# A change to a kernel

A Trainium2 kernel in raw Bass. Each change is traced through the code before it is run; then its result is given, and at the end why.

## The inputs

From the reference program:

~~~python
D_MODEL = 2048
BATCH = 1
SEQ = 256
DEPTH = 1
CHUNK = 64
N_META = 16
Q_BLOCK = 128
N_BRANCH = 2
BRANCH_WIDTH = D_MODEL // 2
HD_A = 128
H_A = BRANCH_WIDTH // HD_A
KV_A = H_A // 2
ROT_A = HD_A // 4
H_IDX = D_MODEL // 128
D_IDX = 64
ROT_IDX = D_IDX // 4
TOPK_MAX = 256
DK_B = 128
H_B = BRANCH_WIDTH // DK_B
DV_B = BRANCH_WIDTH // H_B
ROPE_THETA = 500000.0
EPS = 1e-6
SPLIT_SIZES = (H_A * HD_A, KV_A * HD_A, KV_A * HD_A, BRANCH_WIDTH,
               H_IDX * D_IDX, D_IDX, H_IDX,
               H_B * DK_B, H_B * DK_B, H_B * DV_B, BRANCH_WIDTH,
               N_BRANCH * D_MODEL)
N_IN = sum(SPLIT_SIZES)
GRID_W = 64
HEAD_DIM = 128
N_Q_HEADS = 8
N_KV_HEADS = 2
Q_PER_KV = N_Q_HEADS // N_KV_HEADS
ATTN_W = N_Q_HEADS * HEAD_DIM
KV_W = N_KV_HEADS * HEAD_DIM
ROPE_THETA_2 = 10000.0
HYENA_W = D_MODEL - ATTN_W
HYENA_GROUPS = 8
HYENA_ORDER = 2
SHORT_TAPS = 3
FILTER_EMB = 33
FILTER_HIDDEN = 64
DECAY_TARGET = 1e-2
FAST_DECAY_PCT = 0.3
def setup_inputs(seed=0):
    out = dict(first_inputs(seed))
    for name, value in second_inputs(seed + 1).items():
        if name != "x":
            out[name + "_2"] = value
    return out
def setup_inputs(seed=0):
    import zlib
    import numpy as np
    out = dict(_drawn_inputs(seed))
    spreads = {}
    factors = {'hgrn_lb_logits': 8.0,
     'norm_g': 3.246,
     'q_norm_g': 8.0,
     'k_norm_g': 8.0,
     'idx_k_norm_g': 5.973,
     'hgrn_out_norm_g': 17.35,
     'b_gate_2': 64.0,
     'hy_conv_b_2': 52.792,
     'flt_b1_2': 64.0,
     'flt_b2_2': 64.0,
     'flt_b3_2': 64.0,
     'flt_freq_2': 64.0,
     'q_norm_g_2': 37.091,
     'k_norm_g_2': 28.661,
     'mix_norm_g_2': 2.901,
     'flt_w1_2': 8.0,
     'flt_w2_2': 8.0,
     'flt_w3_2': 8.0,
     'flt_w4_2': 8.0,
     'ffn_norm_g_2': 8.0}
    for name, (base, spread) in spreads.items():
        noise = np.random.default_rng([zlib.crc32(name.encode()), seed]).standard_normal(out[name].shape)
        drawn = base * np.exp(spread * noise) if base else spread * noise
        out[name] = __import__('jax').numpy.asarray(drawn.astype(out[name].dtype))
    for name, factor in factors.items():
        out[name] = (out[name] * factor).astype(out[name].dtype)
    return out
~~~

## The kernel

This version passes the check below. Parts that the changes do not touch are left out, as marked.

~~~python
import math
from contextlib import ExitStack
import numpy as np
import concourse.bass as bass
from concourse import mybir
F32 = mybir.dt.float32
F32R = mybir.dt.float32r
I32 = mybir.dt.int32
ALU = mybir.AluOpType
ACT = mybir.ActivationFunctionType
AX_X = mybir.AxisListType.X
P = 128
D = 2048
T = 256
NT = T // P
META = 16
TM = META + T
KT = D // P
W = 512
EPS = 1e-6
BW = D // 2
BKT = BW // P
HA, KVA, HD = 8, 4, 128
HI, DI = 16, 64
TOPK = 64
CHUNK = 64
# ... lines 27 to 33 stand in the diff
HQ2, HKV2 = 8, 2
U_W = 3 * BW
PROJ2_W = U_W + BW + 2 * HKV2 * HD
FEATS, HID = 33, 64
# ... lines 38 to 45 left out
def hybrid_layers(nc, a, out):
    ctx = ExitStack()
    with ctx:
        base = 4224
        spot = [base]
        def at(name, shape, dt, offset):
            return nc.alloc_sbuf_tensor_at(name, shape, dt, offset=offset)
        def place(name, shape, dt=F32):
            t = at(name, shape, dt, spot[0])
            spot[0] += -(-4 * int(np.prod(shape[1:])) // 32) * 32
            return t
        raw = place("raw", [P, 4, 4, W])
# ... lines 58 to 60 left out
        h_hi = place("h_hi", [P, KT, TM], F32R)
        h_lo = place("h_lo", [P, KT, TM], F32R)
        x1_at = spot[0]
        x1 = place("x1", [P, NT, D])
        ident = place("ident", [P, P])
        vec_a = place("vec_a", [P, 96])
# ... lines 67 to 69 left out
        g_k = place("g_k", [P, HD])
        g_i = place("g_i", [P, DI])
        g_o = place("g_o", [P, HD])
        g_q2 = place("g_q2", [P, HD])
# ... lines 74 to 81 stand in the diff
        ones = place("ones", [P, 1])
        ms = place("ms", [P, 16])
        rt = place("rt", [P, 16])
        rs = place("rs", [P, 16])
# ... lines 86 to 96 left out
        KB = 1024
        y0 = d0 + 56 * KB
        assert y0 + 32 * KB <= nc.sbuf_usable_end, (y0 + 32 * KB, nc.sbuf_usable_end)
        y_hi = at("y_hi", [P, 2, BKT, T], F32R, y0)
        y_lo = at("y_lo", [P, 2, BKT, T], F32R, y0 + 16 * KB)
# ... lines 102 to 107 stand in the diff
        xm = at("xm", [META, D], F32, d0 + 16 * KB)
        junk = at("junk", [P, D], F32, d0 + 32 * KB)
# ... lines 110 to 113 left out
        sq = at("sq", [P, W], F32, d0)
# ... lines 115 to 120 left out
        qb = at("qb", [P, NT, BW], F32, d0 + 46 * KB)
        qa = at("qa", [P, NT, HA * HD], F32, d0 + 22 * KB)
        oa = at("oa", [P, NT, HA * HD], F32, d0 + 22 * KB)
        ka = at("ka", [P, NT, KVA * HD], F32, d0 + 38 * KB)
# ... lines 125 to 134 stand in the diff
        qit = at("qit", [P, HI // 2, T], F32, a0 + 14 * KB)
        kit = at("kit", [P, TM], F32, a0 + 22 * KB)
        wi = at("wi", [P, NT, HI], F32, a0 + 24 * KB + 512)
# ... lines 138 to 163 left out
        f_arg = at("f_arg", [P, P], F32, d0)
# ... lines 165 to 167 left out
        f_h = at("f_h", [P, P], F32, d0 + 2048)
        f_w2 = at("f_w2", [P, P], F32, d0 + 2560)
        f_w3 = at("f_w3", [P, P], F32, d0 + 3072)
        f_w4 = at("f_w4", [P, 2 * BW], F32, d0 + 4 * KB)
# ... lines 172 to 206 left out
        ps = [ctx.enter_context(nc.psum_tensor(f"ps{i}", [P, W], F32)) for i in range(8)]
        def sem(name):
            return ctx.enter_context(nc.semaphore(name))
# ... lines 210 to 218 left out
        kw_done = sem("kw_done")
        kw_lo_kept = sem("kw_lo_kept")
# ... lines 221 to 227 stand in the diff
        split_hi = sem("split_hi")
        split_lo = sem("split_lo")
        half_done = sem("half_done")
        chunk_kept = sem("chunk_kept")
        vec_turned = sem("vec_turned")
# ... lines 233 to 239 left out
        h_lo_kept = sem("h_lo_kept")
# ... lines 241 to 261 left out
        idx_prod = sem("idx_prod")
        idx_relu = sem("idx_relu")
# ... lines 264 to 309 left out
        f_out = sem("f_out")
        f_taps = sem("f_taps")
        f_banks = sem("f_banks")
# ... lines 313 to 345 left out
        w_in, w_branch, w_out = a["w_in"][0], a["w_branch"][0], a["w_out"][0]
        CHUNKS = [(C_QI, W, 0), (C_QI + W, W, 0), (C_QA, W, 0), (C_QA + W, W, 0),
# ... lines 348 to 350 left out
        CHUNK_OF = {c[0]: n for n, c in enumerate(CHUNKS)}
# ... lines 352 to 365 left out
        N_PROJ = Q_P1
# ... lines 367 to 382 stand in the diff
        QT_BANK = [5, 5, 5, 2]
        KA_AT = 8 * CHUNK_OF[C_KA] + KEEP + 2
# ... lines 385 to 403 left out
        TAPS_AT = [8 * Q_OUT1 + 4, 8 * Q_OUT1 + 7]
# ... lines 405 to 407 left out
        OUT_BANK, SPEC_BANK = [2, 5, 6, 7], [5, 6, 7]
# ... lines 409 to 428 left out
        def turned_operand(e):
            def part(w):
# ... lines 431 to 434 left out
        def unit_heads_before(u):
            return sum(len(heads) for _b, heads in IDX_UNITS[:u])
        def tile_rows(w, r0, rows, cols):
            return w[r0:r0 + rows, cols].rearrange("(k p) n -> p k n", p=P)
# ... lines 439 to 445 stand in the diff
                if not first:
                    sp.wait_ge(split_lo, 8 * q + 2 * s - 6)
                dst = raw[:, s, :, 0:width]
                if len(src.shape) == 2:
                    dst = dst.rearrange("p k n -> p (k n)")
                sp.dma_start(dst, src).then_inc(raw_in[s], 16)
            def load_cols(q, w, cols, width=W, first=False):
                for s in range(4):
                    load_unit(q, s, tile_rows(w, s * W, W, cols), width, first)
            def load_branches(q, w0, w1, cols):
                for s in range(4):
                    load_unit(q, s, tile_rows((w0, w1)[s // 2], (s % 2) * W, W, cols))
# ... lines 458 to 468 stand in the diff
            for q, (c0, width, _m) in enumerate(CHUNKS):
                if q:
                    load_cols(q, w_in, slice(c0, c0 + width), width)
# ... lines 472 to 476 left out
            sp.wait_ge(sg_used, 4)
            sp.dma_start(x1[:, :, :], a["x"][0].rearrange("(b p) d -> p b d", p=P)).then_inc(x1_in, 16)
            for j in range(4):
                load_cols(Q_OUT1 + j, w_out, slice(j * W, (j + 1) * W))
            def load_gates(c):
                if c >= 2:
                    sp.wait_ge(gate_biased, c - 1)
# ... lines 484 to 507 left out
            for j in range(4):
                for b in range(NT):
                    sp.wait_ge(final_ready, NT * j + b + 1)
                    sp.dma_start(out[b * P:(b + 1) * P, j * W:(j + 1) * W],
                                 x1[:, b, j * W:(j + 1) * W]).then_inc(out_sem, 16)
            sp.wait_ge(out_sem, 16 * 4 * NT)
        @block.gpsimd
        def _(pool):
            steps = [0]
            def link(ins, before=0):
                steps[0] += 1
                ins.then_inc(gp_step, 1)
                pool.wait_ge(gp_step, before + steps[0])
            const_loads = [
# ... lines 522 to 524 left out
                (stage_a[64:72, :], a["hy_bias_2"].rearrange("o (k p) -> (o k) p", p=P)),
                (stage_a[72:96, :], a["hy_conv_b_2"].rearrange("o (k p) -> (o k) p", p=P)),
# ... lines 527 to 534 stand in the diff
                (g_i[:, :], a["idx_k_norm_g"].broadcast_to([P, DI])),
                (g_o[:, :], a["hgrn_out_norm_g"].broadcast_to([P, HD])),
                (g_q2[:, :], a["q_norm_g_2"].broadcast_to([P, HD])),
                (g_k2[:, :], a["k_norm_g_2"].broadcast_to([P, HD])),
            ]
            for half in range(2):
                lo, hi = HID * half, HID * half + HID
                const_loads.append((stage_c[0:FEATS, lo:hi], a["flt_w1_2"][0]))
                for i, n in enumerate(("flt_b1_2", "flt_b2_2", "flt_b3_2", "flt_freq_2")):
# ... lines 544 to 550 stand in the diff
            pool.wait_ge(vec_kept, 4)
            link(pool.tensor_copy(w1_hi[:, 0:FEATS], vec_c[:, 0:FEATS]))
            link(pool.tensor_tensor(w1_lo[:, :], vec_c[:, 0:FEATS], w1_hi[:, 0:FEATS].bitcast(F32), ALU.subtract))
            first = steps[0]
            per_group = 3 + 3 * 17
            with pool.Fori(0, FEATS // 3) as g:
# ... lines 557 to 566 left out
                for k in range(3):
                    zw, zh, zl = (zf[:, k, i, :] for i in range(3))
                    ww, wh, wl = (w1g[:, i, k:k + 1].broadcast_to([P, P]) for i in range(3))
                    prod, rest, part, total, shift, lost, lost2 = (gp[n][:, :] for n in names)
# ... lines 571 to 581 left out
            pool.memset(gp["part"][:, :], 0.0).then_inc(feat_ready, 1)
        @block.scalar
# ... lines 584 to 590 stand in the diff
                ins.then_inc(act_step, 1)
                act.wait_ge(act_step, steps[0])
            def split_half(q, h, width=W, first=False):
                if first and h == 0:
                    act.wait_ge(raw_first, 16)
                elif h % 2 == 0 or (first and h == 1):
                    act.wait_ge(raw_in[h // 2], 16 * q + 16)
                if not (first and h < 4):
                    act.wait_ge(half_done, 8 * q + h - 3)
                act.activation(w_hi[:, h % 4, :, 0:width], raw[:, h // 2, 2 * (h % 2):2 * (h % 2) + 2, 0:width],
                               ACT.Copy).then_inc(split_hi, 1)
            n_roots = [0]
            def root(*shape):
                n_roots[0] += 1
                act.wait_ge(norm_ms, n_roots[0])
# ... lines 606 to 612 stand in the diff
            def keep_turned_hi(g):
                for e in range(4):
                    for w, (at_slot, bank) in enumerate(TURNS[e]):
                        if g == at_slot + 2:
# ... lines 617 to 620 left out
                            else:
                                for x in range(2):
                                    c = 16 * (1 + e // 2) + 2 * w + x
                                    ins = act.activation(dst[:, x, :], ps[bank][:, x * T:(x + 1) * T], ACT.Copy,
                                                         scale=vec_a[:, c:c + 1])
# ... lines 626 to 686 left out
            def attention_step(g):
# ... lines 688 to 731 left out
                for b in range(NT):
                    if g == ZA_AT + 2 * b:
                        act.wait_ge(chunk_kept, CHUNK_OF[C_ZA + W] + 1)
                        act.wait_ge(idx_prod, len(IDX_UNITS))
                        if b:
                            act.wait_ge(za_sig, 2 * b)
                        act.activation(silu_a[:, :], z[:, b, 0:BW], ACT.Sigmoid).then_inc(za_sig, 1)
                    if g == ZB_AT + 2 * b:
                        act.wait_ge(chunk_kept, CHUNK_OF[C_ZB + W] + 1)
# ... lines 741 to 743 left out
                        act.activation(silu_a[:, :], z[:, b, BW:D], ACT.Sigmoid).then_inc(zb_sig, 1)
            def hgrn_step(g, half):
                e = g - HG_AT[half]
                if e in (2, 4):
                    for i in (e - 2, e - 1):
# ... lines 749 to 754 left out
                        act.activation(forget[:, i, :], ps[6 + i % 2][:, 0:TM], ACT.Sigmoid).then_inc(fq_sig, 1)
# ... lines 756 to 774 left out
                    keep_bank(state[:, :, :].rearrange("p h n -> p (h n)"), 6).then_inc(st_kept, 1)
            def branch_step(g):
# ... lines 777 to 782 stand in the diff
                if g == KW_AT + 3:
                    act.wait_ge(kw_done, 1)
                    act.activation(kwt[:, :], ps[2][0:DI + HI, 0:TM], ACT.Copy).then_inc(kw_copied, 1)
# ... lines 786 to 793 stand in the diff
                                   accum_out=ms[0:p, i:i + 1]).then_inc(sumsq, 1)
# ... lines 795 to 797 left out
                if g == KWT_AT + 2:
# ... lines 799 to 812 stand in the diff
                for half in range(2):
                    hgrn_step(g, half)
            def keep_y_hi(g):
                for i, (at_slot, bank) in enumerate(YT):
# ... lines 817 to 830 left out
            def filter_step(g):
# ... lines 832 to 837 left out
                for half in range(2):
                    if g == FW_AT + 3 + 3 * half:
                        act.dma_start(f_w4[HID * half:HID * half + HID, :], a["flt_w4_2"][0]).then_inc(late_in, 16)
                    if g == FW_AT + 12 + 3 * half:
                        act.dma_start(decay[:, half, :], a["c_decay"][half * P:(half + 1) * P, :]).then_inc(late_in, 16)
                for i in range(3):
                    if g == SIN_AT[i]:
                        act.wait_ge(f_arg_ready, i + 1)
                        act.activation(f_h[:, :], f_r[:, :], ACT.Sin).then_inc(f_sin, 1)
# ... lines 847 to 855 left out
                if 0 <= i < 8:
                    act.wait_ge(f_spec, i + 1)
                    act.activation(filt[:, i % 2, i // 2, :], ps[SPEC_BANK[i % 3]][:, :],
                                   ACT.Copy).then_inc(f_done, 1)
# ... lines 860 to 1027 left out
        def _(dve):
            steps = [0]
            def link(ins):
                steps[0] += 1
                ins.then_inc(dve_step, 1)
                dve.wait_ge(dve_step, steps[0])
            def split_half(q, h, width=W):
                dve.wait_ge(split_hi, 8 * q + h + 1)
                dve.tensor_tensor(w_lo[:, h % 4, :, 0:width], raw[:, h // 2, 2 * (h % 2):2 * (h % 2) + 2, 0:width],
                                  w_hi[:, h % 4, :, 0:width].bitcast(F32), ALU.subtract).then_inc(split_lo, 1)
# ... lines 1038 to 1066 left out
            def stat_step(g):
                for n in range(2):
                    if g == STAT2_AT[n] + 1:
                        dve.wait_ge(sumsq, 5 + 2 * n)
# ... lines 1071 to 1084 stand in the diff
                scr = sq[0:p, 0:groups * d].rearrange("p (g d) -> p g d", d=d)
                link(dve.tensor_tensor(scr, x, x, ALU.mult))
                link(dve.tensor_reduce(ms[0:p, 0:groups], scr, AX_X, ALU.add))
                rstd(p, groups, d)
                link(dve.tensor_tensor(x, x, rs[0:p, 0:groups].unsqueeze(2).broadcast_to([p, groups, d]), ALU.mult))
                link(dve.tensor_tensor(x, x, gain[0:p, :].unsqueeze(1).broadcast_to([p, groups, d]), ALU.mult))
            def rotate(x1_, x2_, cos, sin, tmp, done=None):
                dve.tensor_tensor(tmp[0], x1_, cos, ALU.mult)
                dve.tensor_tensor(tmp[1], x2_, sin, ALU.mult)
                dve.tensor_tensor(tmp[2], x2_, cos, ALU.mult)
                link(dve.tensor_tensor(tmp[3], x1_, sin, ALU.mult))
                dve.tensor_tensor(x1_, tmp[0], tmp[1], ALU.subtract)
                ins = dve.tensor_tensor(x2_, tmp[2], tmp[3], ALU.add)
                if done is None:
                    link(ins)
                else:
                    ins.then_inc(done[0], 1)
                    dve.wait_ge(done[0], done[1])
            def rotate_heads(x, p, groups, half, tab, done=None):
                tmp = [sq[0:p, i * groups * half:(i + 1) * groups * half].rearrange("p (g d) -> p g d", d=half)
                       for i in range(4)]
                cos, sin = (tab[:, i, :].unsqueeze(1).broadcast_to([p, groups, half]) for i in range(2))
                rotate(x[:, :, 0:half], x[:, :, half:2 * half], cos, sin, tmp, done)
# ... lines 1108 to 1114 left out
                                                   ALU.mult, ALU.mult)
                link(ins)
# ... lines 1117 to 1145 stand in the diff
                            ins = dve.tensor_copy(qit[:, x:x + 2, :].rearrange("p h t -> p (h t)"), ps[6 + p][:, :])
                        ins.then_inc(qi_kept, 1)
                    for b in range(NT):
                        if g == QA_AT[i] + b:
# ... lines 1150 to 1166 left out
            def select_step(g):
                u = g - IDX_AT - 2
                if 0 <= u < len(IDX_UNITS):
                    b, heads = IDX_UNITS[u]
                    nk = TM - P if b == 0 else TM
                    dve.wait_ge(idx_relu, u + 1)
# ... lines 1173 to 1182 left out
                for b in range(NT):
                    nk = TM - P if b == 0 else TM
# ... lines 1185 to 1187 left out
                    if slot == 0:
                        dve.wait_ge(idx_acc, HI * (b + 1))
# ... lines 1190 to 1235 left out
            def hgrn_step(g, half):
# ... lines 1237 to 1290 left out
                if e == 0:
                    dve.tensor_tensor(klm[:, :, :], hkey[:, :, 0:META], back[:, :, 0:META], ALU.mult)
                    dve.tensor_tensor(kl[:, :, :], hkey[:, :, META:TM], back[:, :, META:TM], ALU.mult)
                    dve.tensor_tensor(ql[:, :, :], hq[:, :, :], forget[:, :, META:TM], ALU.mult).then_inc(kd_ready, 1)
# ... lines 1295 to 1307 left out
                if e == 9:
                    dve.wait_ge(squared, (3 + half + 1) * NT)
                    rstd(P, 8, HD)
                    for c in range(NT):
                        for i in range(4):
                            cols = slice((h0 + i) * HD, (h0 + i + 1) * HD)
                            zz = z[:, c, BW + (h0 + i) * HD:BW + (h0 + i + 1) * HD]
                            ins = dve.scalar_tensor_tensor(zz, qb[:, c, cols], rs[:, 4 * c + i:4 * c + i + 1], zz,
                                                           ALU.mult, ALU.mult)
                    ins.then_inc(y_ready, 1)
            def branch_step(g):
# ... lines 1319 to 1324 stand in the diff
                                      ALU.subtract).then_inc(kw_lo_kept, 1)
                if g == VEC_AT + 2:
                    for i, (bank, dst, first, n) in enumerate(((5, vec_a, KT, 96), (6, vec_b, 0, 72), (7, vec_c, 0, 37))):
# ... lines 1328 to 1332 left out
                if g == LB_AT:
# ... lines 1334 to 1336 left out
                    dve.tensor_tensor(lb[:, 2, :], vec_a[:, 56:64], lb[:, 0, :], ALU.subtract).then_inc(lb_diff, 1)
# ... lines 1338 to 1347 left out
            def keep_y_lo(g):
                for i, (at_slot, bank) in enumerate(YT):
                    if g == at_slot + 2:
                        dve.wait_ge(y_hi_kept, i + 1)
                        part = slice(2 * (i % 4), 2 * (i % 4) + 2)
                        dve.tensor_tensor(y_lo[:, i // 4, part, :].rearrange("p k t -> p (k t)"), ps[bank][:, :],
                                          y_hi[:, i // 4, part, :].rearrange("p k t -> p (k t)").bitcast(F32),
                                          ALU.subtract).then_inc(y_lo_kept, 1)
# ... lines 1356 to 1372 left out
            def residual(q0, j, n):
                dve.wait_ge(half_done, 8 * (q0 + j) + 8)
                for b in range(NT):
                    cols = x1[:, b, j * W:(j + 1) * W]
                    ins = dve.tensor_tensor(cols, cols, ps[3 * (n % 2) + b][:, :], ALU.add)
                ins.then_inc(x1_ready, 1)
            def sine_args(src, i):
# ... lines 1380 to 1392 left out
                dve.tensor_tensor(f_h[:, :], f_h[:, :], f_m[:, :], ALU.mult).then_inc(f_h_ready, 1)
                dve.wait_ge(f_h_ready, i + 1)
            def filter_step(g):
# ... lines 1396 to 1399 left out
                for i in range(3):
                    if g == SIN_AT[i]:
                        if i == 0:
                            dve.wait_ge(feat_ready, 1)
# ... lines 1404 to 1424 stand in the diff
                    dve.wait_ge(f_abs, 4)
# ... lines 1426 to 1428 left out
                if g == SUM_AT + 4:
                    dve.tensor_tensor(taps[:, 1, :, :], taps[:, 0, :, :], taps[:, 1, :, :], ALU.subtract).then_inc(f_ready, 1)
# ... lines 1431 to 1461 left out
            def rotate2(x, n_heads, b, done):
                for r in range(2):
                    n_t = n_heads * 32
                    tmp = [sq2[:, j * n_t:(j + 1) * n_t].rearrange("p (g d) -> p g d", d=32) for j in range(4)]
# ... lines 1466 to 1667 left out
        def _(pe):
# ... lines 1669 to 1702 left out
            def x1_tile(k, i):
                cols = slice(i * P, (i + 1) * P)
                return x1t[:, k // 4, 0, k % 4, cols], x1t[:, k // 4, 1, k % 4, cols]
            def chunk(q, halves, left, dsts, width=W, step=None, new=None, fresh=False):
                n = 2 * len(halves)
                for x, h in enumerate(halves):
# ... lines 1709 to 1712 left out
                    if isinstance(q, int) and q == 0:
                        pe.wait_ge(h_lo_kept, 2 * h + 2)
# ... lines 1715 to 1725 left out
            def h_tile(k, i):
                cols = slice(0, META) if i == 2 else slice(META + i * P, META + (i + 1) * P)
                return h_hi[:, k, cols], h_lo[:, k, cols]
            def warm(n):
# ... lines 1730 to 1747 stand in the diff
            for k in range(4):
                turn_h(k)
            warm(2)
# ... lines 1751 to 1763 stand in the diff
                        for i in range(4):
                            for b in range(NT):
                                c = (i % 2) * T + b * P
                                ins = pe.transpose(ps[6 + i // 2][:, c:c + P],
# ... lines 1768 to 1786 stand in the diff
                        if p:
                            pe.wait_ge(q_kept, p)
                        if QT_BANK[p] == 2:
                            pe.wait_ge(chunk_kept, CHUNK_OF[C_KA] + 1)
# ... lines 1791 to 1796 left out
                for h, at_slot in enumerate(KT_AT):
                    if g == at_slot:
# ... lines 1799 to 1802 left out
                        elif h < 3:
                            pe.wait_ge(idx_relu, len(IDX_UNITS))
# ... lines 1805 to 1812 left out
                if r == 0 and 0 <= i < NT * HA:
                    b, h = i // HA, i % HA
                    cols = slice((h // 2) * HD, (h // 2) * HD + HD)
# ... lines 1816 to 1831 left out
                if r == 0 and 0 <= i < NT * HA:
                    b, h = i // HA, i % HA
                    nk = TM - P if b == 0 else TM
# ... lines 1835 to 1842 left out
            def hgrn_step(g, half):
# ... lines 1844 to 1872 left out
                if e == 6 or (e >= 7 and (e - 7) % pitch == 0 and lev <= LEVELS):
# ... lines 1874 to 1877 left out
                    for c in range(NT):
                        if lev:
                            pe.wait_ge(level_kept, 2 * (L0 + lev - 1) + c + 1)
                        for i in range(4):
                            cols = slice(c * P, (c + 1) * P)
# ... lines 1883 to 1897 left out
                if e == 2:
                    pe.wait_ge(chunk_kept, CHUNK_OF[C_IB + half * W] + 1)
# ... lines 1900 to 1915 left out
            def y_step(g):
                for i, (at_slot, bank) in enumerate(YT):
                    if g == at_slot:
# ... lines 1919 to 1924 left out
                        if i in (4, 5):
                            pe.wait_ge(chunk_kept, N_PROJ)
# ... lines 1927 to 1935 left out
            def branch_step(g):
                y_step(g)
# ... lines 1938 to 1945 stand in the diff
                    ins.then_inc(kw_done, 1)
                if g == KWT_AT:
# ... lines 1948 to 1950 left out
                    for i in range(3):
                        cols = slice(0, META) if i == 2 else slice(META + i * P, META + (i + 1) * P)
# ... lines 1953 to 1955 left out
                if g == VEC_AT:
                    pe.wait_ge(consts_in, 16 * N_CONSTS)
                    for bank, src, n in ((5, stage_a, 96), (6, stage_b, 72), (7, stage_c, 37)):
                        pe.transpose(ps[bank][:, 0:n], src[:, :], ident[0:n, 0:n]).then_inc(vec_turned, 1)
# ... lines 1960 to 1962 left out
            for n, (c0, width, m) in enumerate(CHUNKS):
                if n >= 2:
                    pe.wait_ge(chunk_kept, n - 1)
# ... lines 1966 to 1976 left out
            def filter_step(g):
                for i, w in ((1, f_w2), (2, f_w3)):
                    if g == SIN_AT[i - 1] + 1:
# ... lines 1980 to 1996 stand in the diff
                    for i in range(BKT):
                        for b in range(NT):
                            ins = pe.matmul(ps[2][:, i:i + 1], absd[:, 0, b, i * P:(i + 1) * P], ones[:, :],
# ... lines 2000 to 2002 left out
                if 0 <= i < 8:
# ... lines 2004 to 2006 left out
                    part, m, c = i // 4, (i // 2) % 2, i % 2
                    cols = slice(c * W, (c + 1) * W)
# ... lines 2009 to 2013 left out
            def branches(q, n, first=False, step=None):
                for i in range(2):
# ... lines 2016 to 2018 left out
                    def y_tile(k, b):
                        cols = slice(b * P, (b + 1) * P)
# ... lines 2021 to 2240 left out
    at = np.arange(T, dtype=f)
# ... lines 2242 to 2281 left out
~~~

## The check

Each version is built for the chip and then run in the instruction-level simulator with its race detector on. The run must end, and the outputs must be finite and agree with the reference within bounds. A version can fail by a data race, a semaphore race, a deadlock, NaN or inf, wrong values, a read of memory that it has not written, or a refusal by the build. The simulator fills memory that was never written with NaN and refuses most reads of bytes that still belong to an earlier tile.

## Change 1, to the kernel above

~~~diff
--- before.py
+++ after.py
@@ -27,7 +27,7 @@
 ROT_A, ROT_I = HD // 4, DI // 4
 THETA_1, THETA_2 = 500000.0, 10000.0
 HB = 8
-N_FIRST, N_CONSTS = 3, 28
+N_FIRST, N_CONSTS = 2, 28
 LEVELS = 7
 C_QA, C_KA, C_VA, C_ZA, C_QI, C_KI = 0, 1024, 1536, 2048, 3072, 4096
 C_WI, C_QB, C_FB, C_IB, C_ZB, C_GATES = 4160, 4176, 5200, 6224, 7248, 8272
@@ -74,8 +74,7 @@
         g_k2 = place("g_k2", [P, HD])
         rope_a = place("rope_a", [P, NT, 2, ROT_A // 2])
         rope_am = place("rope_am", [META, 2, ROT_A // 2])
-        rope_i = place("rope_i", [P, NT, 2, ROT_I // 2])
-        rope_im = place("rope_im", [META, 2, ROT_I // 2])
+        rope_i = place("rope_i", [P, NT + 1, 2, ROT_I // 2])
         rope_2 = place("rope_2", [P, NT, 2, 2, 32])
         masks_at = spot[0]
         masks = place("masks", [P, LEVELS + 1, P], I32)
@@ -102,6 +101,7 @@
         kw_raw = at("kw_raw", [P, KT, DI + HI], F32, y0)
         kw_hi = at("kw_hi", [P, KT, DI + HI], F32R, y0 + 5 * KB)
         kw_lo = at("kw_lo", [P, KT, DI + HI], F32R, y0 + 10 * KB)
+        mg = at("mg", [P, KT, META], F32, y0 + 20 * KB)
         kwt = at("kwt", [DI + HI, TM], F32, y0 + 15 * KB)
         sqj = at("sqj", [P, P], F32, y0 + 31 * KB + 512)
         xt = at("xt", [P, NT, D], F32, d0)
@@ -125,10 +125,8 @@
         kam = at("kam", [META, KVA * HD], F32, d0 + 54 * KB)
         qi = at("qi", [P, NT, HI * DI], F32, d0 + 46 * KB)
         k0 = x1_at + 13 * KB
-        kiw = at("kiw", [P, NT, DI + HI], F32, k0)
-        kim = at("kim", [META, DI + HI], F32, k0 + 640)
-        ki2 = at("ki2", [P, NT, 2, DI], F32, k0 + 960)
-        ki2m = at("ki2m", [META, 2, DI], F32, k0 + 1984)
+        kiw = at("kiw", [P, NT + 1, DI + HI], F32, k0)
+        ki2 = at("ki2", [P, NT + 1, 2, DI], F32, k0 + 960)
         a0 = y0
         qt = at("qt", [P, HA, T], F32, a0)
         kt = at("kt", [P, KVA, TM], F32, a0 + 8 * KB)
@@ -221,7 +219,12 @@
         kw_hi_kept = sem("kw_hi_kept")
         kw_in = sem("kw_in")
         first_in = sem("first_in")
-        x_in = [sem(f"x_in{c}") for c in range(4)]
+        x_in = [sem(f"x_in{c}") for c in range(2)]
+        meta_in = sem("meta_in")
+        meta_turned = sem("meta_turned")
+        meta_scaled = sem("meta_scaled")
+        meta_hi_kept = sem("meta_hi_kept")
+        meta_lo_kept = sem("meta_lo_kept")
         raw_first = sem("raw_first")
         warm_ready = sem("warm_ready")
         raw_in = [sem(f"raw_in{s}") for s in range(4)]
@@ -367,16 +370,17 @@
         KEEP = 10
         LB_AT = 12
         VEC_AT = 8
+        META_AT = 6
         SQUARE_AT = [5, 7, 9]
         STAT_AT = 10
         KW_AT = 9
         KWT_AT = KW_AT + 4
         KI_AT = KWT_AT + 3
         KIT_AT = KI_AT + 4
-        QI_AT = [14, 8 * CHUNK_OF[C_QI + W] + KEEP + 1]
+        QI_AT = [13, 8 * CHUNK_OF[C_QI + W] + KEEP + 1]
         H_BANK = [2 + k % 6 for k in range(KT)]
-        IDX_AT = QI_AT[1] + 5
-        IDX_UNITS = [(0, list(range(e + 6 * u, min(e + 6 * u + 6, HI), 2))) for e in range(2) for u in range(3)] \
+        IDX_AT = QI_AT[1] + 7
+        IDX_UNITS = [(0, list(range(e + 6 * u, min(e + 6 * u + 6, HI), 2))) for u in range(3) for e in range(2)] \
             + [(1, [h]) for h in range(HI)]
         QA_AT = [8 * CHUNK_OF[C_QA + i * W] + KEEP + 2 for i in range(2)]
         QT_AT = [QA_AT[0] + 3, QA_AT[0] + 5, QA_AT[1] + 3, QA_AT[1] + 7]
@@ -439,7 +443,7 @@
         @block.sync
         def _(sp):
             def load_x(c):
-                cols = slice(c * W, (c + 1) * W)
+                cols = slice(c * BW, (c + 1) * BW)
                 for b in range(NT):
                     sp.dma_start(xt[:, b, cols], a["x"][0][b * P:(b + 1) * P, cols]).then_inc(x_in[c], 16)
             def load_unit(q, s, src, width=W, first=False):
@@ -458,11 +462,9 @@
             first_cols = slice(CHUNKS[0][0], CHUNKS[0][0] + W)
             load_x(0)
             sp.dma_start(raw[:, 0, 0:2, :], tile_rows(w_in, 0, 2 * P, first_cols)).then_inc(raw_first, 16)
+            sp.dma_start(raw[:, 0, 2:4, :], tile_rows(w_in, 2 * P, 2 * P, first_cols)).then_inc(raw_in[0], 16)
+            load_unit(0, 1, tile_rows(w_in, W, W, first_cols), first=True)
             load_x(1)
-            sp.dma_start(raw[:, 0, 2:4, :], tile_rows(w_in, 2 * P, 2 * P, first_cols)).then_inc(raw_in[0], 16)
-            load_x(2)
-            load_unit(0, 1, tile_rows(w_in, W, W, first_cols), first=True)
-            load_x(3)
             for s in (2, 3):
                 load_unit(0, s, tile_rows(w_in, s * W, W, first_cols), first=True)
             sp.dma_start(kw_raw[:, :, :], tile_rows(w_in, 0, D, slice(C_KI, C_KI + DI + HI))).then_inc(kw_in, 16)
@@ -527,8 +529,8 @@
                 (stage_b[:, :], a["hy_conv_w_2"][0].rearrange("o (k p) -> (o k) p", p=P)),
                 (rope_a[:, :, :, :], a["c_rope_a"][META:TM].rearrange("(b p) c n -> p b c n", p=P)),
                 (rope_am[:, :, :], a["c_rope_a"][0:META]),
-                (rope_i[:, :, :, :], a["c_rope_i"][META:TM].rearrange("(b p) c n -> p b c n", p=P)),
-                (rope_im[:, :, :], a["c_rope_i"][0:META]),
+                (rope_i[:, 0:NT, :, :], a["c_rope_i"][META:TM].rearrange("(b p) c n -> p b c n", p=P)),
+                (rope_i[:, NT, :, :], a["c_rope_i"][0:P]),
                 (rope_2[:, :, :, :, :], a["c_rope_2"].rearrange("(b p) c r n -> p b c r n", p=P)),
                 (g_q[:, :], a["q_norm_g"].broadcast_to([P, HD])),
                 (g_k[:, :], a["k_norm_g"].broadcast_to([P, HD])),
@@ -544,7 +546,7 @@
                     const_loads.append((stage_c[FEATS + i:FEATS + i + 1, lo:hi], a[n]))
             const_loads.append((masks[:, :, :], a["c_masks"]))
             assert len(const_loads) == N_CONSTS
-            pool.wait_ge(x_in[1], 16 * NT)
+            pool.wait_ge(x_in[0], 16 * NT)
             for dst, src in const_loads:
                 pool.dma_start(dst, src).then_inc(consts_in, 16)
             link(pool.memset(feat_sum[:, :], 0.0))
@@ -584,7 +586,7 @@
         def _(act):
             act.dma_start(ident[:, :], a["c_ident"]).then_inc(first_in, 16)
             act.dma_start(stage_a[0:16, :], a["norm_g"].rearrange("o (k p) -> (o k) p", p=P)).then_inc(first_in, 16)
-            act.dma_start(xm[:, :], a["meta_tokens"]).then_inc(first_in, 16)
+            act.dma_start(xm[:, :], a["meta_tokens"]).then_inc(meta_in, 16)
             steps = [0]
             def link(ins):
                 steps[0] += 1
@@ -606,7 +608,7 @@
                 act.activation(rt[0:shape[0], 0:shape[1]], ms[0:shape[0], 0:shape[1]], ACT.Sqrt).then_inc(norm_rt, 1)
             def keep_h_hi(k):
                 act.wait_ge(h_turned, k + 1)
-                act.activation(h_hi[:, k, :], ps[H_BANK[k]][:, 0:TM], ACT.Copy, scale=vec_a[:, k:k + 1]
+                act.activation(h_hi[:, k, META:TM], ps[H_BANK[k]][:, 0:T], ACT.Copy, scale=vec_a[:, k:k + 1]
                                ).then_inc(h_hi_kept, 1)
             for k in range(4):
                 keep_h_hi(k)
@@ -777,6 +779,9 @@
                 if 2 <= g < KT // 2:
                     for k in (2 * g, 2 * g + 1):
                         keep_h_hi(k)
+                if g == META_AT + 2:
+                    act.wait_ge(meta_scaled, 1)
+                    act.activation(h_hi[:, :, 0:META], mg[:, :, :], ACT.Copy).then_inc(meta_hi_kept, 1)
                 if g == KW_AT - 2:
                     act.wait_ge(kw_in, 16)
                     act.activation(kw_hi[:, :, :], kw_raw[:, :, :], ACT.Copy).then_inc(kw_hi_kept, 1)
@@ -786,8 +791,9 @@
                 if g in SQUARE_AT:
                     i = SQUARE_AT.index(g)
                     if i == 0:
-                        for c in range(4):
+                        for c in range(2):
                             act.wait_ge(x_in[c], 16 * NT)
+                        act.wait_ge(meta_in, 16)
                         act.wait_ge(stats_clear, 1)
                     p = P if i < NT else META
                     act.activation(junk[0:p, :], xt[:, i, :] if i < NT else xm[:, :], ACT.Square,
@@ -799,14 +805,14 @@
                     act.wait_ge(kw_turned, 1)
                     for i in range(3):
                         p = META if i == 2 else P
-                        ins = act.activation(kim[:, :] if i == 2 else kiw[:, i, :], ps[5][0:p, i * (DI + HI):(i + 1) * (DI + HI)],
+                        ins = act.activation(kiw[0:p, i, :], ps[5][0:p, i * (DI + HI):(i + 1) * (DI + HI)],
                                              ACT.Copy, scale=rx[0:p, i:i + 1])
                     ins.then_inc(kw_kept, 1)
                 if g == LB_AT:
                     act.wait_ge(lb_diff, 1)
                     act.activation(lb[:, 1:3, :], lb[:, 1:3, :], ACT.Exp).then_inc(lb_exp, 1)
                 attention_step(g)
-                for at, n in ((KI_AT, (P, 2)), (KI_AT + 1, (META, 1)), (QA_AT[0], (P, 8)), (QA_AT[1], (P, 8)),
+                for at, n in ((KI_AT, (P, 3)), (QA_AT[0], (P, 8)), (QA_AT[1], (P, 8)),
                               (KA_AT, (P, 12))):
                     if g == at:
                         root(*n)
@@ -1071,14 +1077,15 @@
                         rstd(P, 2, D, keep=True)
             dve.memset(junk[:, 0:W], 0.0).then_inc(warm_ready, 1)
             link(dve.memset(ones[:, :], 1.0))
+            link(dve.memset(kiw[:, NT, :], 0.0))
             dve.memset(ms[:, :], 0.0).then_inc(stats_clear, 1)
             dve.wait_ge(vec_turned, 1)
             dve.tensor_copy(vec_a[:, 0:KT], ps[2][:, 0:KT]).then_inc(vec_kept, 1)
             dve.wait_ge(vec_kept, 1)
             def keep_h_lo(k):
                 dve.wait_ge(h_hi_kept, k + 1)
-                dve.scalar_tensor_tensor(h_lo[:, k, :], ps[H_BANK[k]][:, 0:TM], vec_a[:, k:k + 1],
-                                         h_hi[:, k, :].bitcast(F32), ALU.mult, ALU.subtract).then_inc(h_lo_kept, 1)
+                dve.scalar_tensor_tensor(h_lo[:, k, META:TM], ps[H_BANK[k]][:, 0:T], vec_a[:, k:k + 1],
+                                         h_hi[:, k, META:TM].bitcast(F32), ALU.mult, ALU.subtract).then_inc(h_lo_kept, 1)
             for k in range(4):
                 keep_h_lo(k)
             def head_norm(x, p, groups, d, gain):
@@ -1117,29 +1124,28 @@
             def norm_step(g):
                 if g == KI_AT:
                     dve.wait_ge(kw_kept, 1)
-                    head_norm(kiw[:, :, 0:DI], P, 2, DI, g_i)
+                    head_norm(kiw[:, :, 0:DI], P, NT + 1, DI, g_i)
                 if g == KI_AT + 1:
-                    head_norm(kim[:, 0:DI].unsqueeze(1), META, 1, DI, g_i)
+                    half = ROT_I // 2
+                    tmp = [sq[:, i * 3 * half:(i + 1) * 3 * half].rearrange("p (g d) -> p g d", d=half)
+                           for i in range(4)]
+                    rotate(kiw[:, :, 0:half], kiw[:, :, half:2 * half], rope_i[:, :, 0, :], rope_i[:, :, 1, :], tmp)
                 if g == KI_AT + 2:
-                    for b in range(NT):
-                        rotate_heads(kiw[:, b:b + 1, 0:DI], P, 1, ROT_I // 2, rope_i[:, b])
-                    rotate_heads(kim[:, 0:DI].unsqueeze(1), META, 1, ROT_I // 2, rope_im)
                     for i in range(2):
                         dve.tensor_copy(ki2[:, :, i, :], kiw[:, :, 0:DI])
-                        dve.tensor_copy(ki2m[:, i, :], kim[:, 0:DI])
-                    dve.tensor_scalar(wi[:, :, :], kiw[:, :, DI:DI + HI], HI ** -0.5 * DI ** -0.5, None,
+                    dve.tensor_scalar(wi[:, :, :], kiw[:, 0:NT, DI:DI + HI], HI ** -0.5 * DI ** -0.5, None,
                                       ALU.mult).then_inc(ki_ready, 1)
                     dve.wait_ge(ki_ready, 1)
                 if g == KIT_AT + 2:
                     dve.wait_ge(ki_turned, 1)
                     dve.tensor_copy(kit[:, :], ps[2][:, 0:TM]).then_inc(ki_kept, 1)
                 for i in range(2):
-                    if g == QI_AT[i]:
-                        dve.wait_ge(chunk_kept, CHUNK_OF[C_QI + i * W] + 1)
-                        for b in range(NT):
+                    for b in range(NT):
+                        if g == QI_AT[i] + b:
+                            dve.wait_ge(chunk_kept, CHUNK_OF[C_QI + i * W] + 1)
                             rotate_heads(qi_h[:, b, 8 * i:8 * i + 8, :], P, 8, ROT_I // 2, rope_i[:, b],
                                          (qi_ready, NT * i + b + 1))
-                    if g == QI_AT[i] + 4:
+                    if g == QI_AT[i] + 5:
                         dve.wait_ge(qi_turned, i + 1)
                         for p in range(2):
                             x = 4 * i + 2 * p
@@ -1319,6 +1325,15 @@
                 if 2 <= g < KT // 2:
                     for k in (2 * g, 2 * g + 1):
                         keep_h_lo(k)
+                if g == META_AT + 2:
+                    dve.wait_ge(meta_turned, 1)
+                    dve.tensor_tensor(mg[:, :, :], ps[2][:, 0:KT * META].rearrange("p (k t) -> p k t", t=META),
+                                      vec_a[:, 0:KT].unsqueeze(2).broadcast_to([P, KT, META]),
+                                      ALU.mult).then_inc(meta_scaled, 1)
+                if g == META_AT + 3:
+                    dve.wait_ge(meta_hi_kept, 1)
+                    dve.tensor_tensor(h_lo[:, :, 0:META], mg[:, :, :], h_hi[:, :, 0:META].bitcast(F32),
+                                      ALU.subtract).then_inc(meta_lo_kept, 1)
                 if g == KW_AT - 2:
                     dve.wait_ge(kw_hi_kept, 1)
                     dve.tensor_tensor(kw_lo[:, :, :], kw_raw[:, :, :], kw_hi[:, :, :].bitcast(F32),
@@ -1404,21 +1419,21 @@
                         else:
                             dve.wait_ge(f_prod, i)
                         sine_args(ps[3 * i - 3][:, 0:P] if i else feat_sum[:, :], i)
-                for half in range(2):
-                    for c in range(2):
-                        if g == TAPS_AT[half] + 2 + c:
+                for c in range(2):
+                    for half in range(2):
+                        if g == TAPS_AT[c] + 2 + half:
                             dve.wait_ge(late_in, 16 * 4)
                             dve.wait_ge(turn_done, 8)
+                            dve.wait_ge(f_out, 4 * c + 4)
                             for part in range(2):
-                                i = 4 * half + 2 * part + c
-                                dve.wait_ge(f_out, 4 * half + 4)
                                 ins = dve.tensor_tensor(taps[:, part, half, c * W:(c + 1) * W],
-                                                        ps[OUT_BANK[i % 4]][:, :],
+                                                        ps[OUT_BANK[2 * half + part]][:, :],
                                                         decay[:, half, c * W:(c + 1) * W], ALU.mult)
                             link(ins)
+                            if half and c == 0:
+                                dve.tensor_copy(f_arg[:, 0:1], ones[:, :]).then_inc(f_banks, 1)
                             if half == 0 and c:
                                 link(dve.memset(taps[0:1, 1, 0, :], 0.0))
-                                dve.tensor_copy(f_arg[:, 0:1], ones[:, :]).then_inc(f_banks, 1)
                             if half and c:
                                 dve.tensor_copy(f_n[:, 0:1], ones[:, :]).then_inc(f_taps, 1)
                 if g == SUM_AT:
@@ -1730,18 +1745,16 @@
                 for _ in range(n):
                     pe.matmul(ps[0][:, :], junk[:, 0:P], junk[:, 0:W], start=True, stop=True)
             def turn_h(k):
-                if k % 4 == 0:
-                    pe.wait_ge(x_in[k // 4], 16 * NT)
+                if k % 8 == 0:
+                    pe.wait_ge(x_in[k // 8], 16 * NT)
                 if k >= 6:
                     pe.wait_ge(h_lo_kept, k - 6 + 1)
                 bank = ps[H_BANK[k]]
-                pe.transpose(bank[:, 0:META], xm[:, k * P:(k + 1) * P], ident[0:META, 0:META])
                 for b in range(NT):
-                    ins = pe.transpose(bank[:, META + b * P:META + (b + 1) * P], xt[:, b, k * P:(k + 1) * P],
-                                       ident[:, :])
+                    ins = pe.transpose(bank[:, b * P:(b + 1) * P], xt[:, b, k * P:(k + 1) * P], ident[:, :])
                 ins.then_inc(h_turned, 1)
             pe.wait_ge(warm_ready, 1)
-            warm(2)
+            warm(4)
             pe.wait_ge(first_in, 16 * N_FIRST)
             pe.transpose(ps[2][:, 0:KT], stage_a[0:KT, :], ident[0:KT, 0:KT]).then_inc(vec_turned, 1)
             pe.wait_ge(vec_kept, 1)
@@ -1751,13 +1764,14 @@
             def attention_step(g):
                 if g == KIT_AT:
                     pe.wait_ge(ki_ready, 1)
-                    pe.transpose(ps[2][:, 0:META], ki2m[:, :, :].rearrange("p c d -> p (c d)"), ident[0:META, 0:META])
+                    pe.transpose(ps[2][:, 0:META], ki2[0:META, NT, :, :].rearrange("p c d -> p (c d)"),
+                                 ident[0:META, 0:META])
                     for b in range(NT):
                         ins = pe.transpose(ps[2][:, META + b * P:META + (b + 1) * P],
                                            ki2[:, b, :, :].rearrange("p c d -> p (c d)"), ident[:, :])
                     ins.then_inc(ki_turned, 1)
                 for x in range(2):
-                    if g == QI_AT[x] + 1:
+                    if g == QI_AT[x] + 2:
                         pe.wait_ge(qi_ready, NT * x + NT)
                         if x:
                             pe.wait_ge(qi_kept, 1)
@@ -1768,19 +1782,22 @@
                                                    qi[:, b, (4 * x + i) * P:(4 * x + i + 1) * P], ident[:, :])
                         ins.then_inc(qi_turned, 1)
                 u = g - IDX_AT
-                if 0 <= u < len(IDX_UNITS):
+                if 0 <= u < len(IDX_UNITS) and u % 2 == 0:
                     b, heads = IDX_UNITS[u]
                     nk = TM - P if b == 0 else TM
                     if u == 0:
                         pe.wait_ge(qi_kept, 2)
                         pe.wait_ge(ki_kept, 1)
-                    if u >= 2:
-                        pe.wait_ge(idx_relu, u - 1)
-                    for x, h in enumerate(heads):
-                        rows = slice((h % 2) * DI, (h % 2) * DI + DI)
-                        ins = pe.matmul(ps[6 + u % 2][:, x * nk:(x + 1) * nk], qit[rows, h // 2, b * P:(b + 1) * P],
-                                        kit[rows, 0:nk], start=True, stop=True)
-                    ins.then_inc(idx_prod, 1)
+                    else:
+                        pe.wait_ge(idx_relu, u)
+                    for x in range(len(heads)):
+                        for e in range(2):
+                            h = IDX_UNITS[u + e][1][x]
+                            rows = slice(e * DI, e * DI + DI)
+                            ins = pe.matmul(ps[6 + e][:, x * nk:(x + 1) * nk], qit[rows, h // 2, b * P:(b + 1) * P],
+                                            kit[rows, 0:nk], start=True, stop=True)
+                            if x == len(heads) - 1:
+                                ins.then_inc(idx_prod, 1)
                 for p, at_slot in enumerate(QT_AT):
                     if g == at_slot:
                         pe.wait_ge(q_ready, 2 * (p // 2) + 2)
@@ -1938,8 +1955,16 @@
                 if g < KT // 2 - 2:
                     for k in (2 * g + 4, 2 * g + 5):
                         turn_h(k)
+                if g == META_AT:
+                    pe.wait_ge(meta_in, 16)
+                    pe.wait_ge(h_lo_kept, KT - 3)
+                    for k in range(KT):
+                        ins = pe.transpose(ps[2][:, k * META:(k + 1) * META], xm[:, k * P:(k + 1) * P],
+                                           ident[0:META, 0:META])
+                    ins.then_inc(meta_turned, 1)
                 if g == KW_AT:
                     pe.wait_ge(kw_lo_kept, 1)
+                    pe.wait_ge(meta_lo_kept, 1)
                     for k in range(KT):
                         ins = product(ps[2][0:DI + HI, 0:TM], (kw_hi[:, k, :], kw_lo[:, k, :]), h_hi[:, k, :],
                                       h_lo[:, k, :], k == 0, k == KT - 1)
@@ -1980,17 +2005,19 @@
                         pe.wait_ge(fw_in, 16 * 4)
                         pe.wait_ge(f_h_ready, i)
                         pe.matmul(ps[3 * i - 3][:, 0:P], w[:, :], f_h[:, :], start=True, stop=True).then_inc(f_prod, 1)
-                for half in range(2):
-                    if g == TAPS_AT[half]:
+                for c in range(2):
+                    if g == TAPS_AT[c]:
                         pe.wait_ge(f_h_ready, 3)
                         pe.wait_ge(late_in, 16 * 4)
                         pe.wait_ge(br_kept, 4)
-                        if half:
+                        if c:
                             pe.wait_ge(f_banks, 1)
-                        rows = slice(HID * half, HID * half + HID)
-                        for i in range(4):
-                            pe.matmul(ps[OUT_BANK[i]][:, :], f_h[rows, :], f_w4[rows, i * W:(i + 1) * W],
-                                      start=True, stop=True).then_inc(f_out, 1)
+                        for part in range(2):
+                            i = 2 * part + c
+                            for half in range(2):
+                                rows = slice(HID * half, HID * half + HID)
+                                pe.matmul(ps[OUT_BANK[2 * half + part]][:, :], f_h[rows, :],
+                                          f_w4[rows, i * W:(i + 1) * W], start=True, stop=True).then_inc(f_out, 1)
                 if g == SPEC_AT - 1:
                     pe.wait_ge(f_ready, 2)
                     pe.wait_ge(f_taps, 1)
~~~

### Trace

1. Inventory, in diff order.
- `N_FIRST` 3→2; `rope_im` folds into `rope_i[P, 3, 2, 8]`.
- New `mg` at y0+20K; `kim`/`ki2m` fold into `kiw[P,3,80]` and `ki2[P,3,2,64]`.
- `x_in` has two entries; five `meta_*` semaphores are added.
- `META_AT` = 6, `QI_AT[0]` = 13, `IDX_AT` = `QI_AT[1]+7`; the `IDX_UNITS` order changes.
- Loads of x become halves of 1024 columns and are reordered; the `rope_i` constants, the pool wait and `meta_in` change.
- ACT: `keep_h_hi` without meta, the meta copy, `kiw` evictions, one root of (P,3).
- DVE: `kiw` memset, `keep_h_lo`, index-key norm and rotation, QI spread over slots, meta scaling, taps by column half.
- PE: `turn_h`, warm(4), KIT, QI, paired index matmuls, meta transposes, taps.

2. Start-up counts. ACT now issues two DMAs on `first_in`, so `16 * N_FIRST` = 32 is reached. `load_x(c)` issues NT = 2 DMAs per c, giving 32 = `16*NT`. `turn_h` waits at k = 0 on x_in[0] (columns 0..1023, k 0..7) and at k = 8 on x_in[1]. Constants remain 28: two rope entries are replaced by two. `a["c_rope_i"][0:P]` needs 128 of 272 rows; in bounds. The sync queue's first loads carry `first=True`, so nothing blocks load_x(1).

3. Addresses. `rope_i` is 3·2·8·4 = 192 B, which equals the former 128+64, so later `place` calls do not move. `kiw` is 3·80·4 = 960 B and `ki2` starts at k0+960; its 1536 B end at 2496, where `ki2m` ended. `mg` is 1 KiB at y0+20K; kw_lo ends at 15K, kwt at 16 KiB + 64 B, sqj starts at 31.5K. It lies inside `qit` (14K..22K), in heads 4..7's part, which DVE writes at slot 24. ACT's read of `mg` is closed by `dve.wait_ge(meta_hi_kept, 1)` at slot 9. Other tenants of these bytes in left-out lines cannot be checked, nor can early tenants of `kiw`'s bytes.

4. Does the meta transpose hit a bank in use? Bank 2 serves k = 0, 6, 12. PE at slot 6 waits `h_lo_kept` ≥ 13, so k = 12 is fully kept; its `h_lo` follows `h_hi`. Sixteen transposes fill columns 0..255 of one bank, and nothing accumulates across them. The `xm` read is preceded by `pe.wait_ge(meta_in, 16)`. DVE at slot 8 waits `meta_turned`, reads one PSUM input plus SBUF `vec_a`, and writes `mg`. ACT waits `meta_scaled`; DVE waits `meta_hi_kept`; PE's KW at slot 9 waits `meta_lo_kept`, which also covers reuse of ps[2]. Operand shapes agree at [128,16,16].

5. Can this chain lock? PE slot 6 needs k = 12, kept by ACT and DVE in slot 6 from turns PE made in slot 4. Chunk 0 already needs `h_lo_kept` 2h+2, meaning slot h's keeps at half h, so this reach is not new. ACT slot 8 waits on DVE slot 8, as the LB pair does at `LB_AT`. PE slot 9 waits on DVE slot 9, whose split needs ACT's split 9 and hence `half_done` ≥ 6: earlier PE halves. No cycle appears.

6. Does any reader take meta columns before slot 9? `h_tile` returns them for i = 2. The four printed chunk entries carry 0 in the third place, and KW is behind `meta_lo_kept` on the in-order PE. The uses of that third field are left out.

7. Index keys. The new `kiw[:, NT, :]` memset covers partitions 16..127, and ACT overwrites 0..15 after `stats_clear`, which DVE raises after the linked memset. Zero rows pass the norm: the printed EPS is 1e-6, though `rstd`'s body is left out. `head_norm` uses sq[0:192] as [3,64]. Root count: DVE makes one `rstd` of 3 groups and ACT one `root(P,3)`, so both sides lose one. Rotation temporaries are 24 columns each, matching [3,8]. Its first link covers the four products and its last link the results before the slot-18 copies. Unlinked `ki2` copies precede the `wi` op whose `ki_ready` is awaited, in a strict FIFO. KIT reads ki2[0:16, 2], all written.

8. QI. DVE rotates b = 0 at slot 13 and b = 1 at 14, with `qi_ready` 1, 2; PE transposes at 15 on `NT * x + NT` = 2; DVE copies at 18. For x = 1: 19, 20, then PE at 21 behind `qi_kept` 1, copy at 24. `IDX_AT` = 26 waits `qi_kept` 2. `rope_i` at slot 13 follows DVE's slot-10 vector copies of PE output that was itself behind `consts_in`. The rotation also waits for chunk 0 kept.

9. Index pairs. Units are now [0,2,4],[1,3,5],[6,8,10],[7,9,11],[12,14],[13,15], then 16 singles: 22 in all, even, each pair equal in length and `b`. For u = 0, x = 0: h = 0 goes to rows 0..63, bank 6; h = 1 to rows 64..127, bank 7. The Trainium skill's PSUM page says different row tiles must not write one bank together; here each row tile keeps its own bank. Widths: 3·144 = 432 and 272, under 512. `idx_prod` rises on the last e = 0 matmul, then the last e = 1; the skill's TensorE page states matmuls complete in program order, so value u+1 means unit u.

10. Is reuse safe? At u = 2 PE waits `idx_relu` ≥ 2, so both banks are read; at u = 20 it waits 20. A lock would require relu of unit u-1 to need something PE issues later. That product was issued in the previous pair. DVE's printed consumer runs at `IDX_AT + 2 + u`. ACT's exact relu slot is left out, as are slots derived from `IDX_AT`; nothing printed makes a cycle. `unit_heads_before` recomputes from the new list.

11. Taps. For c = 0, PE issues i = 0 for halves 0, 1 into banks 2, 6, then i = 2 into 5, 7. DVE reads `OUT_BANK[2 * half + part]`, the same mapping, after `f_out` 4, then 8. Row halves own separate banks. DVE slots relative to 8·Q_OUT1 are 6, 7, 9, 10. `f_banks` rises at 7 after a linked last read, and PE at 7 waits for it, as before. The row-0 memset runs at 9, after c = 0 and c = 1 of half 0 are written; `f_taps` still rises last, at 10.
Could a reader have relied on half 0 being complete at `f_banks`? ACT's absolute-value lines are left out; the printed PE spectrum step waits `f_taps`.

12. Weighing: no printed line yields a fault. The riskiest new access is the late write of meta columns in `h_hi`/`h_lo`, closed before KW by `pe.wait_ge(meta_lo_kept, 1)`. Remaining doubt lies in hidden aliases and slot constants. The forecast is a pass.

Verdict before the run: it passes the check (chance of passing: 77 in 100).

### Result

The version passed the check. It also gave the right result on a Trainium2 chip.

## Why change 1 passed

A near version failed with a data race:

~~~text
PsumBankConflict: PSUM bank conflict (core 0): PE WRITE(ps6) and the earlier DVE READ(ps6) both use PSUM bank 6, partitions 0-31, and nothing orders them: the earlier instruction is DVE instruction #32 and engine PE is only synchronized with DVE instructions through #31.
Prior Instruction I-3599 : DVE TensorTensor wait:S[meta_turned]>=1 out=[dt.float32@mg_89_set:[[256, 128], [1, 256]]] in=[dt.float32@ps6_set:[[512, 128], [1, 256]], dt.float32@vec_a_56_set:[[96, 128], [1, 16], [0, 16]]] op=AluOpType.mult  update:S[meta_scaled]++1
[cut]
~~~

From that version to this one:

~~~diff
--- before.py
+++ after.py
@@ -1328,5 +1328,5 @@
                 if g == META_AT + 2:
                     dve.wait_ge(meta_turned, 1)
-                    dve.tensor_tensor(mg[:, :, :], ps[6][:, 0:KT * META].rearrange("p (k t) -> p k t", t=META),
+                    dve.tensor_tensor(mg[:, :, :], ps[2][:, 0:KT * META].rearrange("p (k t) -> p k t", t=META),
                                       vec_a[:, 0:KT].unsqueeze(2).broadcast_to([P, KT, META]),
                                       ALU.mult).then_inc(meta_scaled, 1)
@@ -1960,5 +1960,5 @@
                     pe.wait_ge(h_lo_kept, KT - 3)
                     for k in range(KT):
-                        ins = pe.transpose(ps[6][:, k * META:(k + 1) * META], xm[:, k * P:(k + 1) * P],
+                        ins = pe.transpose(ps[2][:, k * META:(k + 1) * META], xm[:, k * P:(k + 1) * P],
                                            ident[0:META, 0:META])
                     ins.then_inc(meta_turned, 1)
~~~

The easiest place to break was the bank for the meta transposes. PE fills it at `META_AT` = 6, and DVE reads it at slot 8 in the op that raises `meta_scaled`. The bank must then stay untouched by PE until that read ends.

With `ps[2]`, PE's next printed write to the bank is the key/weight product at `KW_AT` = 9. It stands behind `pe.wait_ge(meta_lo_kept, 1)`. DVE raises that count in an op that waits `meta_hi_kept`, which ACT raises after `meta_scaled`, so the PSUM read has finished. On the earlier side, `pe.wait_ge(h_lo_kept, KT - 3)` is 13, which covers k = 12, bank 2's last tenant.

With `ps[6]`, the next write is likely the `VEC_AT` = 8 transpose into banks 5, 6, 7. Its printed wait is only `consts_in`, a DMA count, and `meta_lo_kept` comes one slot later. The message fits: the earlier access is the DVE op updating `meta_scaled`, instruction #32, and PE is synchronized only through #31. It does not print the PE instruction.

The rule is in the message and in the Trainium skill's PSUM page: two engines on one bank and quadrant must be ordered. The near version on a chip: not run.

The trace in hindsight. The forecast was right. Step 4 decided it: the slot-9 wait on `meta_lo_kept` "also covers reuse of ps[2]", and 13 keeps free the bank from k = 12. No step's conclusion proved false; one label in step 3 did: `qit`'s entries 4..7 are head pairs, read as `h // 2`, so they hold heads 8..15, not heads 4..7. Recounted and holding: `qit` rewrite of `mg`'s bytes at slot 24, 22 index units, widths 432 and 272, tap banks 2, 6, 5, 7. Step 12 named the `h_hi`/`h_lo` columns as riskiest; the same wait guards the bank, though the trace did not set bank 2 against banks 5, 6, 7, refilled at slot 8. Steps 3, 6, 10 and 11 left hidden tenants, chunk entries, relu slots and absolute-value lines open; the pass settles them for the simulator, and the chip run gave the right result.

To carry over. When a change borrows a PSUM bank for a short transpose, find the next TensorE write to that same bank and check that a wait before it covers the borrower's read; a wait one slot later protects only banks reused after it.
